# A change to a kernel

A Trainium2 kernel in Tile. Each change is traced through the code before it is run; then its result is given, and at the end why.

## The inputs

From the reference program:

~~~python
D_MODEL = 1024
BATCH = 1
SEQ = 256
DEPTH = 2
CTX_LEN = 256
GRID_W = 64
N_MIXERS = 3
E_BRANCH = 2 * D_MODEL
MLA_HEADS = D_MODEL // 64
MLA_NOPE = 128
MLA_ROPE = 64
MLA_V = 128
MLA_WIDTH = MLA_HEADS * MLA_V
MLA_Q_RANK = D_MODEL // 4
MLA_KV_RANK = D_MODEL // 8
MLA_SPLITS = (MLA_Q_RANK, MLA_Q_RANK + MLA_KV_RANK, MLA_Q_RANK + MLA_KV_RANK + MLA_ROPE)
MLA_IN = MLA_Q_RANK + MLA_KV_RANK + MLA_ROPE + MLA_WIDTH
ROPE_BASE = 10000.0
Q_BLOCK = 128
S5_GROUP = 16
S5_GROUPS = E_BRANCH // S5_GROUP
S5_STATE = 64
S5_CHUNK = 128
DT_MIN = 0.001
DT_MAX = 0.1
CONV_WIDTH = 31
CONV_PAD = CONV_WIDTH // 2
DEEPNORM_ALPHA = (2.0 * DEPTH) ** 0.25
DEEPNORM_BETA = (8.0 * DEPTH) ** -0.25
NORM_EPS = 1e-6
DEPTH_2 = 1
CHUNK = 64
LEFT_CHUNKS = 8
HEAD_DIM = 64
N_HEADS_A = 8
N_HEADS_B = 8
WIDTH_A = N_HEADS_A * HEAD_DIM
WIDTH_B = N_HEADS_B * HEAD_DIM
MAX_REL = 128
N_REL = 2 * MAX_REL + 1
QUERY_BLOCK = 128
D_FF = 2816
CONV_WIDTH_2 = 3
EPS = 1e-6
def setup_inputs(seed=0):
    out = dict(first_inputs(seed))
    for name, value in second_inputs(seed + 1).items():
        if name != "x":
            out[name + "_2"] = value
    return out
def setup_inputs(seed=0):
    import zlib
    import numpy as np
    out = dict(_drawn_inputs(seed))
    spreads = {}
    factors = {'ctx': 8.0,
     'c_ctx': 6.617,
     'b_mod': 8.0,
     'mla_w_in': 2.807,
     'mla_q_norm': 8.0,
     'mla_kv_norm': 8.0,
     'mla_w_uq': 6.922,
     'mla_w_uk': 7.618,
     'mla_w_uv': 2.925,
     'mla_w_out': 3.103,
     's5_w_in': 3.854,
     's5_lam_re': 64.0,
     's5_lam_im': 64.0,
     's5_log_dt': 64.0,
     's5_b_re': 64.0,
     's5_b_im': 64.0,
     's5_c_re': 64.0,
     's5_c_im': 64.0,
     's5_d': 4.21,
     's5_w_glu': 3.796,
     's5_b_glu': 8.0,
     's5_w_out': 3.754,
     'norm1_g_2': 5.758,
     'q_norm_g_2': 8.0,
     'k_norm_g_2': 8.0,
     'rel_bias_2': 3.764,
     'norm2_g_2': 3.782,
     'ffn_conv_b_2': 7.822}
    for name, (base, spread) in spreads.items():
        noise = np.random.default_rng([zlib.crc32(name.encode()), seed]).standard_normal(out[name].shape)
        drawn = base * np.exp(spread * noise) if base else spread * noise
        out[name] = __import__('jax').numpy.asarray(drawn.astype(out[name].dtype))
    for name, factor in factors.items():
        out[name] = (out[name] * factor).astype(out[name].dtype)
    return out
~~~

## The kernel

This version passes the check below. Parts that the changes do not touch are left out, as marked.

~~~python
import math
from contextlib import ExitStack
import numpy as np
import concourse.bass as bass
import concourse.bacc as bacc
import concourse.tile as tile
from concourse import mybir
from concourse.bass_utils import run_bass_kernel_spmd
F32 = mybir.dt.float32
F32R = mybir.dt.float32r
AF = mybir.ActivationFunctionType
ALU = mybir.AluOpType
AX = mybir.AxisListType
PSUM = bass.MemoryType.PSUM
DRAM = bass.MemoryType.DRAM
P = 128
D = 1024
KT = 8
NL = 256
NT = 512
HM = 16
ALPHA = 4.0 ** 0.25
EPS = 1e-6
MLA_SCALE = 192.0 ** -0.5
TWO_PI = 2.0 * math.pi
# ... lines 26 to 29 left out
ROUND = 1.5 * 2.0 ** 23
V_COND, V_BMOD, V_LN, V_NRM, V_QN, V_KVN = 0, 16, 64, 96, 112, 114
V_DSK, V_BGLU, V_QG, V_KG, V_CW, V_CB, V_END = 115, 147, 179, 180, 181, 313, 357
C_ID, C_BLK, C_TRI, C_CAU, C_COS, C_SIN, C_DG, C_END = 0, 128, 256, 384, 512, 768, 1024, 1040
PRE_LATE = 1
SUM_LAST = 2
WARM = (0, 0, 0, 0)
FR = 4
FRT = ("raw", "whi", "wlo", "raw")
FRK = (range(7), range(7, 8))
RAW_TILES = (8, 12, 9, 13, 10, 14, 11, 15)
RAW_TAGS = ("raw", "whi")
RUNS = (4,)
X2A = 4
FILLS = (3, 1, 2, 0, 1, 1, 0, 1, 1, 1, 1)
LNA = True
LNC = 2
NR = 2
TPM = (1, 2, 3, 4)
TOEP = 0
ZGM = 6
PREM = (1, 1, 1, 1, 1, 1, 0, 0)
HLL = False
NAT = (6, 8)
X1L = True
RK = ((0,0,None),(0,0,8),(1,0,None),(1,0,8))
TA = (4, 0, 5, 1, 6, 2, 7, 3)
RQ_AT = 10
ORD = ("p", "d", "s")
KS = (0, 0)
KVP = True
HALVES = ("T0", "K4", 0, "B", 1, "B", 2, "B", 3, "X", "B", "T1")
S5_LATE = 16
LATE_AT = ()
SL1 = 1
SL2 = 1
GREST = 3
KB = 2
FIRST_OUT = 2
GFIRST = 1
GPACE = 12
BOTH = False
UB = True
TZ = 2
S5_EARLY = 10
S5_SPLIT = range(2, 8)
GLU_PLAIN = 3
GLU_EARLY = 6
S5_UNITS = ((0,), (1,), (2,), (3,))
S5_PLAN = [("sums",0),("sums",1,(0,38)),("sums",2,(0,25),(1,25)),("sums",3,(1,25),(2,25)),("direct",0,4),("gates",0,5),("outputs",0,4),("scan",(1,13),(3,13)),("direct",4,8),("gates",5,13),("outputs",4,8),("direct",8,12),("scan",(2,38),(3,38)),("y",0,2),("gates",13,16),("outputs",8,12),("direct",12,16),("scan",(3,12)),("y",2,3),("glu",0,2),("outputs",12,16),("y",3,4),("glu",2,6)]
def _token_order():
    s, c = np.meshgrid(np.arange(4), np.arange(64), indexing="ij")
    return (4 * c + s).reshape(-1)
def _constants():
    tok = _token_order()
    pos_r, pos_c = tok // 64, tok % 64
    inv = np.float32(10000.0) ** (-np.arange(16, dtype=np.float32) / np.float32(16))
    ar = (pos_r[:, None].astype(np.float32) * inv).astype(np.float32)
    ac = (pos_c[:, None].astype(np.float32) * inv).astype(np.float32)
    ang = np.concatenate([ar, ar, ac, ac], axis=1)
    sign = np.concatenate([-np.ones(16), np.ones(16), -np.ones(16), np.ones(16)])
    cos = np.cos(ang.astype(np.float64)).T
    sin = (np.sin(ang.astype(np.float64)) * sign).T
    i = np.arange(P)
    c = np.zeros((P, C_END), np.float32)
    c[:, C_ID:C_ID + P] = np.eye(P)
    c[:, C_BLK:C_BLK + P] = (i[:, None] // 64 == i[None, :] // 64) / 64.0
    c[:, C_TRI:C_TRI + P] = i[:, None] >= i[None, :]
# ... lines 98 to 103 left out
def _feat(v):
    return np.asarray(v).reshape(-1, P).T
def _tiles(w, mb, ks=8):
    k, m = w.shape
    t = w.reshape(k // (P * ks), ks, P, m // mb, mb)
    return np.ascontiguousarray(t.transpose(3, 0, 2, 1, 4)).reshape(-1, P, ks * mb)
# ... lines 110 to 116 left out
    def mod_cols(l, j):
        return a["w_mod"][l][:, j * 512:(j + 1) * 512]
# ... lines 119 to 179 left out
class Builder:
    def __init__(self, tc, A, out, dbg=None):
        self.tc, self.nc, self.A, self.out = tc, tc.nc, A, out
        self.dbg = dbg or {}
        self.n = 0
    def t(self, pool, shape, dt=F32, tag=None, bufs=None):
        self.n += 1
        name = f"{tag or 'x'}_{self.n}"
        return pool.tile(list(shape), dt, name=name, tag=tag or name, bufs=bufs)
    def ps(self, tag="a", shape=(P, 512), dt=F32):
        return self.t(self.psp, shape, dt, tag, {"a": 4, "b": 2, "c": 2}[tag])
    def dump(self, name, ap):
        if name in self.dbg:
            self.nc.sync.dma_start(out=self.dbg[name], in_=ap)
    def mm(self, out, l, r, start, stop):
        self.last = self.ins(self.nc.tensor.matmul(out, l, r, start=start, stop=stop))
    @staticmethod
    def ins(x):
        return getattr(x, "ins", x)
    def mm3(self, out, l, r, start, stop):
        self.mm(out, l[0], r[0], start, False)
        self.mm(out, l[0], r[1], False, False)
        self.mm(out, l[1], r[0], False, stop)
    def split(self, hi, lo, src):
        self.nc.scalar.copy(hi, src)
        return self.tt(lo, src, hi.bitcast(F32), ALU.subtract)
    def stream(self, src, n):
        nc = self.nc
        raw = self.t(self.wp, [P, n], F32, "raw", 3)
        self.load = self.ins(nc.sync.dma_start(out=raw, in_=src))
        hi = self.t(self.wp, [P, n], F32R, "whi", 3)
        lo = self.t(self.wp, [P, n], F32R, "wlo", 3)
        self.split(hi, lo, raw)
        return hi, lo
    def unit(self, name, i, ks, mb):
        hi, lo = self.stream(self.A[name][i], ks * mb)
        v = lambda x: x.rearrange("p (k m) -> p k m", k=ks)
        return v(hi), v(lo)
    def linear(self, ps, name, i0, nu, ks, x, tok, start=True, stop=True, u0=0):
        for u in range(nu):
            hi, lo = self.unit(name, i0 + u, ks, P)
            for k in range(ks):
                kk = (u0 + u) * ks + k
                self.mm3(ps, (hi[:, k], lo[:, k]), (x[0][:, kk, tok], x[1][:, kk, tok]),
                         start and u == 0 and k == 0, stop and u == nu - 1 and k == ks - 1)
    def linear32(self, ps, name, i, x, tok):
        for _ in self.linears32([ps], name, [i], x, tok):
            pass
    def linears32(self, ps, name, ms, x, tok):
        raw = []
        for i in ms:
            raw.append(self.t(self.wp, [P, KT, P], F32, "raw", 3))
            self.nc.sync.dma_start(out=raw[-1].rearrange("p k m -> p (k m)"), in_=self.A[name][i])
        for k in range(KT):
            for w, p in zip(raw, ps):
                self.mm(p, w[:, k], x[:, k, tok], k == 0, k == KT - 1)
            yield
    def tt(self, out, a, b, op):
        return self.ins(self.nc.vector.tensor_tensor(out, a, b, op=op))
    def rstd(self, out, src, eps):
        if self.cols(out) > NL:
            self.nc.scalar.activation(out, src, AF.Ln, bias=eps)
            self.nc.scalar.activation(out, out, AF.Exp, scale=-0.5)
        else:
            self.nc.scalar.activation(out, src, AF.Sqrt, bias=eps)
            self.nc.vector.reciprocal(out, out)
    @staticmethod
    def cols(ap):
        return math.prod(ap.shape[1:])
    def early_table(self, pool, n, after):
        w = self.t(pool, [P, 1], F32, "warm", 1)
        self.nc.scalar.activation(w, after, AF.Ln if n > NL else AF.Sqrt, scale=0.0, bias=self.eps)
    def run(self):
        tc, nc = self.tc, self.nc
        with ExitStack() as es:
            self.cp = es.enter_context(tc.tile_pool(name="cst", bufs=1))
            self.wp = es.enter_context(tc.tile_pool(name="wts", bufs=3))
            self.big = es.enter_context(tc.tile_pool(name="big", bufs=1))
            self.psp = es.enter_context(tc.tile_pool(name="ps", bufs=1, space=PSUM))
            self.dp = es.enter_context(tc.tile_pool(name="dr", bufs=1, space=DRAM))
            self.consts()
            self.scratch()
            pool = lambda n, side=None: tc.tile_pool(name=n, bufs=1, side=side, reuse_waits="tile")
# ... lines 263 to 278 left out
    def s16(self, shape, dt=F32):
        return self.t(self.big, shape, dt, "s16", 5)
# ... lines 281 to 299 left out
    def scratch(self):
        d = lambda shape, n: self.t(self.dp, shape, F32, n)
        self.BTd = d([16, P, 1024], "BTd")
        self.CCd = d([16, P, 1024], "CCd")
        self.Kd = d([P, 16, 112], "Kd")
        self.Td = d([P, 64, 64], "Td")
        self.To = d([P, 64, 64], "To")
        self.FEd = d([P, 2304], "FEd")
        self.LAd = d([P, 24, P], "LAd")
        self.sgd = d([16, P, NL], "sgd")
        self.ud = d([P, 16, 4, P], "ud")
        self.yd = d([P, 16, 4, 64], "yd")
    def mod_steps(self, g):
        nc = self.nc
        ps = self.ps("a")
# ... lines 315 to 335 left out
        yield
    def mod_first(self, hf):
        nc = self.nc
        ps = self.ps("b")
# ... lines 340 to 351 left out
        for b in range(4):
            nc.tensor.transpose(pt[:, b].rearrange("p a b -> p (a b)"), rows[:, b * P:(b + 1) * P], self.ident)
        m = self.mod0.rearrange("p b (j h) r -> p b j h r", h=2)[:, :, :, hf]
        bias = self.vec[:, V_BMOD:V_BMOD + 16].rearrange("p (b j h) -> p b j h", b=4, h=2)[:, :, :, hf]
        self.tt(m, pt[:, :, 0:2, 0:2], bias.unsqueeze(3).to_broadcast([P, 4, 2, 2]), ALU.add)
        self.tt(m, m, pt[:, :, 2:4, 0:2], ALU.add)
        nc.vector.tensor_scalar(m[:, :, 1], m[:, :, 1], 1.0, None, op0=ALU.add)
        yield
    def region1(self, pool):
        self.mods = [self.t(self.cp, [P, 4, 4, 2]) for _ in range(3)]
        self.mod0, self.modg, self.mod1 = self.mods
        with pool("l0t") as self.l0t, pool("keep") as keep:
            with pool("pre0") as pre:
                FE, L4 = self.s5_factors(keep, pre)
                gates = self.mla_in()
                next(gates)
            with pool("pre1") as pre:
                bg = self.s5_pre(FE, self.pre_tiles(pre), 0, S5_EARLY)
                next(bg)
                next(bg)
                next(bg)
                with self.tc.issue_after(self.first_loads):
                    self.nc.sync.dma_start(out=self.FEd[:, :2048], in_=FE.rearrange("p f r g s -> p (f r g s)"))
                    self.nc.sync.dma_start(out=self.FEd[:, 2048:], in_=L4.rearrange("p r g -> p (r g)"))
                for m in range(HM - GREST):
                    next(gates)
                    if m * (S5_EARLY - 3) // GPACE != (m + 1) * (S5_EARLY - 3) // GPACE:
                        next(bg, None)
                for _ in bg:
                    pass
        return gates
    @staticmethod
    def sh(m, kt, r):
        return m[:, kt % 4, kt // 4, r:r + 1]
    @staticmethod
    def sc(m, kt, r):
        return m[:, kt % 4, 2 + kt // 4, r:r + 1]
    def gt(self, l, kt, r):
        return self.modg[:, kt % 4, 2 * l + kt // 4, r:r + 1]
    def rope(self, pool, out, x, tag, bufs=2):
        nc = self.nc
        cos = self.cst[:, C_COS:C_COS + NL]
        sin = self.cst[:, C_SIN:C_SIN + NL]
        r = self.t(pool, [P, NL], F32, tag, bufs)
        nc.vector.stream_shuffle(r, x, [j + 16 if j < 16 else j - 16 for j in range(32)])
        self.tt(r, r, sin, ALU.mult)
        self.tt(out, x, cos, ALU.mult)
        self.tt(out, out, r, ALU.add)
    def mla_in(self):
# ... lines 401 to 405 left out
        al = slice(0, NT)
        def ready(hf):
            kts = range(4 * hf, 4 * hf + 4)
            for kt in kts:
                for r in range(2):
                    sl = slice(r * NL, (r + 1) * NL)
                    nc.vector.tensor_scalar(xT[:, kt, sl], xT[:, kt, sl], self.sc(self.mod0, kt, r), self.sh(self.mod0, kt, r),
                                            op0=ALU.mult, op1=ALU.add)
            for kt in kts:
                self.h_last = self.split(hh[:, kt], hl[:, kt], xT[:, kt])
        def load(hf):
            for kt in range(4 * hf, 4 * hf + 4):
                nc.sync.dma_start(out=xT[:, kt], in_=self.A["xT"][:, kt])
        def half(ps, i, hf, plain=False):
            w = self.A["w_in1"][i][:, 512 * hf:512 * hf + 512]
            if plain:
                raw = self.t(self.wp, [P, 512], F32, "raw", 3)
# ... lines 423 to 425 left out
            for k in range(4):
                kk, c = 4 * hf + k, slice(k * P, (k + 1) * P)
                if plain:
                    self.mm(ps, raw[:, c], xT[:, kk], kk == 0, kk == KT - 1)
                else:
                    self.mm3(ps, (hi[:, c], lo[:, c]), (hh[:, kk], hl[:, kk]), kk == 0, kk == KT - 1)
        self.gates = [self.s16([P, 8, NT]) for _ in range(2)]
        first = [self.ps() for _ in range(4)]
        with self.in_order(*ORD):
            fm = [self.mod_first(hf) for hf in range(2)]
            self.keep_busy(self.ones[256], KS[0])
            for _ in range(4):
                next(fm[0])
                self.keep_busy(self.ones[256], KS[1])
            load(0)
            for op in HALVES:
                if op == "T0":
                    next(fm[0])
                    self.tables()
                    ready(0)
                elif op == "B":
                    next(fm[1])
                elif op[:1] == "K" if isinstance(op, str) else False:
                    self.keep_busy(self.ones[256], int(op[1:]))
                elif op == "X":
                    load(1)
                elif op == "T1":
                    next(fm[1])
                    ready(1)
                else:
                    half(first[op], op, 0, KVP and op == 0)
        mk = lambda shape: (self.t(l0, shape, F32R), self.t(l0, shape, F32R))
        self.ckv = mk([P, NT])
        self.V = mk([P, 4, P])
        self.qn = mk([P, 2, NT])
        self.kr = mk([P, NT])
        tmp = self.t(self.l0t, [P, NT], F32, "ltmp", 5)
        half(first[0], 0, 1, True)
        kv = self.t(self.l0t, [P, NT], F32, "ltmp", 5)
# ... lines 465 to 477 left out
        for j in range(2):
# ... lines 479 to 484 left out
            self.mm(pss, self.ones[256], sq, j == 0, j == 1)
            qs.append(q)
        rs = self.t(self.l0t, [P, NT], F32, "ltmp", 5)
        self.rstd(rs, pss, self.eps)
# ... lines 489 to 492 left out
        ps = first[3]
# ... lines 494 to 501 left out
        for m in range(HM):
            ps = self.ps()
            self.linear(ps, "w_in1", 4 + m, 1, KT, h, al)
            nc.scalar.activation(self.gates[m // 8][:, m % 8], ps, AF.Silu)
            yield
    def mla_heads(self, rest):
# ... lines 508 to 557 left out
            def rotary(ps, x, q, keys, stop):
                self.mm(ps, x[:, q], self.kr[0][:, keys], False, False)
                self.mm(ps, x[:, q], self.kr[1][:, keys], False, stop)
# ... lines 561 to 588 left out
        def values(h):
            pt_l, pt_c = st.pop(("pt", h))
            po = self.ps("a")
            for k in range(4):
                self.mm3(po[:, lat], (self.V[0][:, k], self.V[1][:, k]), (pt_l[0][:, k], pt_l[1][:, k]), k == 0, k == 3)
            for k in range(2):
                self.mm3(po[:, cx], (self.V[0][:, 2 + k], self.V[1][:, 2 + k]), (pt_c[0][:, k], pt_c[1][:, k]), k == 0, k == 1)
            o = pair([P, NT], "o", 2)
            self.split(o[0], o[1], po)
            st["o", h] = o
        def outputs(h):
            if h < 0:
                return
# ... lines 602 to 633 left out
    def softmax(self, pool, ps, n, scale, tag, bufs=2):
        nc = self.nc
        st = self.t(pool, [P, 4], F32, "st", 6)
        p = self.t(pool, [P, n], F32, tag, bufs)
        nc.vector.tensor_reduce(st[:, 0:1], ps, axis=AX.X, op=ALU.max)
        nc.vector.tensor_scalar(st[:, 1:2], st[:, 0:1], -scale, None, op0=ALU.mult)
        nc.scalar.activation(p, ps, AF.Exp, bias=st[:, 1:2], scale=scale, accum_out=st[:, 2:3])
        nc.vector.reciprocal(st[:, 3:4], st[:, 2:3])
        nc.vector.tensor_scalar(p, p, st[:, 3:4], None, op0=ALU.mult)
        return p
    def sums(self, pool, n, mean, tag="q", bufs=2, last=1):
        nc = self.nc
        pm = self.ps("b", (P, n)) if mean else None
# ... lines 647 to 649 left out
        def add(kt, z):
            sq = acc[0] if kt == 0 else self.t(pool, [P, n], F32, tag, bufs)
            nc.scalar.activation(sq, z, AF.Square)
            for i, (p, x) in list(enumerate(((pq, sq), (pm, z))[:1 + mean]))[::-1]:
                if 0 < kt < m:
                    self.tt(acc[i], first[0] if i and kt == 1 else acc[i], x, ALU.add)
                if kt >= m - 1:
                    self.mm(p, self.ones[1024], x if kt >= m else acc[i], kt == m - 1, kt == KT - 1)
            if kt == 0:
                first.append(z)
            if kt == KT - 2:
                self.early_table(pool, n, z[:, 0:1])
        first = []
        return add, pm, pq
    def keep_busy(self, x, n):
        if n:
            ps = self.ps("c", (P, x.shape[1]))
            for _ in range(n):
                self.mm(ps, self.ones[1024], x, True, True)
    def in_order(self, *engines):
        e = mybir.EngineType
        return self.tc.manual_schedule(engines={dict(v=e.DVE, s=e.Activation, g=e.Pool, p=e.PE, d=e.SP)[x] for x in engines})
# ... lines 672 to 702 left out
    def out_first(self):
        self.pp = [self.ps() for _ in range(2)]
        for i in range(2):
            self.linear(self.pp[i], "w_out1", 2 * i, 1, 8, self.acts[0], slice(0, NT), True, False)
    def mla_out(self, pool):
# ... lines 708 to 711 left out
        FE = self.t(tmp, [P, 2, 2, P, 4])
# ... lines 713 to 719 left out
        GB = self.t(tmp, [P, KT, 4])
# ... lines 721 to 725 left out
        def scaled(kt):
            nc.scalar.activation(zG[:, kt, :NL], z[:, kt, :NL], AF.Copy, scale=G[:, kt, 0:1])
            nc.vector.tensor_scalar(zG[:, kt, NL:], z[:, kt, NL:], G[:, kt, 1:2], None, op0=ALU.mult)
# ... lines 729 to 754 left out
        def each(kt):
            b, c = slice(0, NL), slice(NL, NT)
            nc.scalar.activation(z2[:, kt, c], z[:, kt, c], AF.Identity, scale=G[:, kt, 1:2], bias=Bt[:, kt, 1:2])
            self.h1_last = self.ins(nc.vector.tensor_scalar(
                z2[:, kt, b], z[:, kt, b], G[:, kt, 0:1], Bt[:, kt, 0:1], op0=ALU.mult, op1=ALU.add))
        z2 = self.s16([P, KT, NT])
# ... lines 761 to 765 left out
        def extra(i):
            for k in range(KT):
                self.mm(px[:, i], ws[i][:, k], GB[:, k], k == 0, k == KT - 1)
        with self.tc.issue_after(self.last):
            for i, k0, k1 in RK:
                if k1 is None:
# ... lines 772 to 791 left out
        rs, mu = self.layernorm(tmp, z, pm, pq, NT, each, normed)
        for i in range(len(NAT), NR):
            normed(rs, mu, i)
        room.close()
        for kt in range(KT):
            with self.tc.issue_after(self.h1_last) if X1L else ExitStack():
                nc.scalar.activation(self.x1[:, kt], z[:, kt, :NL], AF.Identity, scale=lng(0, kt), bias=lnb(0, kt))
        z = z2
        self.h1 = z
        self.dump("x1", self.x1)
    def s5_factors(self, keep, pre):
        nc = self.nc
        FE = self.t(keep, [P, 2, 2, P, 4])
        Fm, Em = FE[:, 0], FE[:, 1]
        lam = self.t(pre, [P, 3, P])
        nc.sync.dma_start(out=lam, in_=self.A["lam"])
        new = lambda: self.t(pre, [P, P], F32, "sp", 14)
        ts = lambda o, i, a, b, p, q: nc.vector.tensor_scalar(o, i, a, b, op0=p, op1=q)
        re, dt, x, th = new(), new(), new(), new()
# ... lines 811 to 820 left out
        ts(d, em, -1.0, 1.0, ALU.mult, ALU.add)
        nc.vector.reciprocal(d, d)
        nc.vector.scalar_tensor_tensor(em, em, 2.0, d, op0=ALU.mult, op1=ALU.mult)
        n = new()
        ts(n, th, 1.0 / TWO_PI, None, ALU.mult, ALU.bypass)
        ts(n, n, ROUND, None, ALU.add, ALU.bypass)
        ts(n, n, -ROUND, None, ALU.add, ALU.bypass)
        for cw in (CW1, CW2, CW3):
            nc.vector.scalar_tensor_tensor(th, n, -cw, th, op0=ALU.mult, op1=ALU.add)
        ts(th, th, -3.1415925, 3.1415925, ALU.max, ALU.min)
        s2, c2 = new(), new()
        half = self.t(pre, [P, 1])
        nc.gpsimd.memset(half, math.pi / 2)
        nc.scalar.activation(s2, th, AF.Sin, scale=0.5)
        nc.scalar.activation(c2, th, AF.Sin, scale=0.5, bias=half)
        sn, cm = new(), new()
        nc.vector.scalar_tensor_tensor(sn, s2, 2.0, c2, op0=ALU.mult, op1=ALU.mult)
        nc.vector.scalar_tensor_tensor(cm, s2, -2.0, s2, op0=ALU.mult, op1=ALU.mult)
        Lp = self.t(pre, [P, 2, 4, P])
        ts(s2, cm, 1.0, None, ALU.add, ALU.bypass)
        self.tt(Lp[:, 0, 0], ex, s2, ALU.mult)
        self.tt(Lp[:, 1, 0], ex, sn, ALU.mult)
        nr = new()
        self.tt(nr, em, s2, ALU.mult)
        self.tt(nr, nr, cm, ALU.add)
        ni = Lp[:, 1, 0]
        t1, t2 = new(), new()
        self.cmul(pre, Lp[:, :, 1:2], Lp[:, :, 0], Lp[:, :, 0:1])
        self.cmul(pre, Lp[:, :, 2:4], Lp[:, :, 1], Lp[:, :, 0:2])
        Q = self.t(pre, [P, 2, 4, P])
        self.tt(t1, re, re, ALU.mult)
        self.tt(t2, im, im, ALU.mult)
        self.tt(d, t1, t2, ALU.add)
        nc.vector.reciprocal(d, d)
        self.tt(t1, nr, re, ALU.mult)
        self.tt(t2, ni, im, ALU.mult)
        self.tt(t1, t1, t2, ALU.add)
        self.tt(Q[:, 0, 0], t1, d, ALU.mult)
        self.tt(t1, ni, re, ALU.mult)
        self.tt(t2, nr, im, ALU.mult)
        self.tt(t1, t1, t2, ALU.subtract)
        self.tt(Q[:, 1, 0], t1, d, ALU.mult)
        self.cmul(pre, Q[:, :, 1:4], Q[:, :, 0], Lp[:, :, 0:3])
        f, b = slice(0, 64), slice(64, 128)
        gs = lambda x: x.rearrange("p s g -> p g s")
        def tables():
            for ri in range(2):
                nc.scalar.copy(Em[f, ri], gs(Lp[f, ri]))
                nc.scalar.copy(Em[b, ri], gs(Lp[b, ri, ::-1]))
            for ri in range(2):
                nc.gpsimd.tensor_copy(Fm[f, ri], gs(Q[f, ri, ::-1]))
                nc.gpsimd.tensor_copy(Fm[b, ri], gs(Q[b, ri]))
            nc.scalar.copy(L4, Lp[:, :, 3])
        L4 = self.t(keep, [P, 2, P])
        self.tables = tables
        return FE, L4
    def cmul(self, pool, o, a, b):
        k, n = b.shape[2], b.shape[3]
        t = [self.t(pool, [P, 2, 3, n], F32, "cm", 2)[:, :, :k] for _ in range(2)]
        for j in range(2):
            x = a[:, j].unsqueeze(1).unsqueeze(1).to_broadcast([P, 2, k, n])
            self.tt(t[j], x, b[:, ::-1] if j else b, ALU.mult)
        self.tt(o[:, 0], t[0][:, 0], t[1][:, 0], ALU.subtract)
        self.tt(o[:, 1], t[0][:, 1], t[1][:, 1], ALU.add)
    def s5_steps(self, pool):
        nc = self.nc
        cur = self.t(pool, [P, 2, P])
        nc.gpsimd.dma_start(out=cur.rearrange("p r g -> p (r g)"), in_=self.FEd[:, 2048:])
        for l in range(6):
            LA = self.t(pool, [P, 4, P], F32, "LA", 2)
            nc.scalar.copy(LA[:, 0:2], cur)
# ... lines 892 to 898 left out
    def pre_tiles(self, pool):
        bufs = dict(bc=2, bt=3, Bp=2, BT=2, sk=2)
        return lambda tag, shape: self.t(pool, shape, F32, tag, bufs.get(tag, 1))
    def late_tiles(self, A, B):
        off, at = dict(FE=(A, 0, 1), Bp=(A, 2048, 1), bt=(A, 3072, 2), zc=(B, 0, 1), Ks=(B, 1792, 1), zb=(B, 2240, 1),
                       bc=(B, 2752, 2), sk=(B, 3776, 2)), {}
        def new(tag, shape):
            if tag in ("BT", "CC"):
                return self.t(self.wp, shape, F32, {"BT": "whi", "CC": "wlo"}[tag], 3)
            T, o, bufs = off[tag]
            n = math.prod(shape[1:])
            i = at[tag] = (at.get(tag, -1) + 1) % bufs
            v = T[:, o + i * n:o + i * n + n]
            names = "abcde"[:len(shape) - 1]
            return v.rearrange("p (%s) -> p %s" % (" ".join(names), " ".join(names)),
                               **{c: d for c, d in zip(names, shape[1:])})
        return new
    def s5_pre(self, FE, new, sb0, sb1):
        nc = self.nc
        Fm, Em = FE[:, 0], FE[:, 1]
        f, b = slice(0, 64), slice(64, 128)
        zb = new("zb", [P, 2, 8, 32])
        zc = new("zc", [P, 8, 2, 112])
        for z in (zb, zc):
            nc.gpsimd.memset(z, 0.0)
        for sb in range(sb0, sb1):
            bc = new("bc", [P, 4, 8, 16])
            nc.gpsimd.dma_start(out=bc.rearrange("p a b c -> p a (b c)"), in_=self.A["bc"][sb])
            g = slice(8 * sb, 8 * sb + 8)
            fac = lambda T, ri: T[:, ri, g].unsqueeze(2).to_broadcast([P, 8, 16, 4])
            val = lambda j: bc[:, j].unsqueeze(3).to_broadcast([P, 8, 16, 4])
            tmp = lambda: new("bt", [P, 8, 64])
            Bt = new("Bp", [P, 2, 8, 64])
            Bp = Bt.rearrange("p r g (i s) -> p r g s i", s=4)
            CC = new("CC", [P, 8, 2, 64])
            at = lambda x: x.rearrange("p g (o t) -> p g o t", t=4)
            for j, T, o in ((0, Fm, lambda ri: Bt[:, ri]), (2, Em, lambda ri: CC[:, :, ri])):
                with self.tc.issue_after(self.h_last) if sb >= PRE_LATE else ExitStack():
                    m1, m2 = tmp(), tmp()
                    self.tt(at(m1), fac(T, 0), val(j), ALU.mult)
# ... lines 939 to 945 left out
                    else:
                        nc.vector.scalar_tensor_tensor(o(1), m1, -1.0, m2, op0=ALU.mult, op1=ALU.subtract)
            with self.tc.issue_after(self.first_loads) if sb < 2 else ExitStack():
                (nc.sync if sb < 2 else nc.gpsimd).dma_start(
                    out=self.CCd[sb], in_=CC.rearrange("p g r c -> p (g r c)"))
            BT = new("BT", [P, 4, 2, P])
            for q in range(2):
                pt = self.ps("c", (P, 2, 2, P))
                for e in range(2):
                    pr = 2 * q + e
                    for ri in range(2):
                        src = Bt[:, ri, 2 * pr:2 * pr + 2].rearrange("p g x -> p (g x)")
                        nc.tensor.transpose(pt[:, e, ri], src, self.ident)
                nc.scalar.copy(BT[:, 2 * q:2 * q + 2], pt)
            nc.scalar.dma_start(out=self.BTd[sb], in_=BT.rearrange("p a b c -> p (a b c)"))
# ... lines 961 to 989 left out
    def s5_toeplitz(self, sb0, sb1, part=range(8)):
        Kv = self.Kd.rearrange("(q j) i c -> j i q c", j=2)
        q = slice(4 * sb0, 4 * sb1)
        for j in range(2):
            for s in range(4):
                if 4 * j + s not in part:
                    continue
                r = 64 * j + s
                self.nc.gpsimd.dma_start(out=self.Td[r:r + 61:4, q], in_=Kv[j, :, q, 16 * (3 - s):16 * (3 - s) + 64])
    def s5(self):
# ... lines 1000 to 1032 left out
        def place(m, ps):
            u = self.t(l1, [P, 4, 2, 64], F32, "Ub", 2) if UB else self.t(self.wp, [P, 4, 2, 64], F32, "wlo", 3)
            nc.scalar.copy(u, ps.rearrange("p (r s c) -> p s r c", r=2, s=4))
            nc.scalar.dma_start(out=self.ud[8 * m:8 * m + 8].rearrange("g i s c -> (g i) (s c)"),
                                in_=u.rearrange("p s r c -> p (s r c)"))
            take_back(m)
        def take_back(m):
            U[m] = self.t(l1, [P, 4, 2, 64], F32, "U", 4)
            self.u_read = self.ins(nc.gpsimd.dma_start(out=U[m].rearrange("p q r c -> p q (r c)"),
                                                       in_=udr[:, 4 * m:4 * m + 4]))
        def chunk_sums(m):
            un, od = unit[m // 4], m % 2
            w = 32 * len(S5_UNITS[un])
            m0 = 4 * S5_UNITS[un][0]
            if m == m0:
                Sl[un] = [(late.pop(0) if late else self.s16([P, 4096])).rearrange("p (n r w) -> p n r w", r=2, w=w)
                          for _ in S5_UNITS[un]]
            if not od:
                Sc["x"] = self.t(l1, [P, 64, 2, 16], F32, "Sc", 2)
            S = Sc["x"]
            BT = self.t(self.wp, [P, 4, 2, P], F32, "whi", 3)
            nc.sync.dma_start(out=BT.rearrange("p a b c -> p (a b c)"), in_=self.BTd[m])
            ev = lambda x: x.rearrange("p q r c -> p c r q")
            for q in range(0, 4, 2):
                pS = [self.ps("a", (P, 2, 2, 2, 64)) for _ in range(2)]
                for e in range(2):
                    for ri in range(2):
                        for d, s in ((f, 1), (b, -1)):
                            for j in range(2):
                                rw = slice(64 * j, 64 * j + 64)
                                self.mm(pS[j][d, e, ri], BT[rw, q + e, ri, d], U[m][rw, q + e, :, ::s], True, True)
                for j in range(2):
                    g0 = 2 * q + j
# ... lines 1066 to 1074 left out
            LA = self.t(l1, [P, 24, 16], F32, "LA", 2)
            nc.gpsimd.dma_start(out=LA, in_=self.LAd[:, :, 8 * m - 8:8 * m + 8])
            for l in range(6):
                w, n = 1 << l, 32 >> l
                yield from self.scan_tree(S[:, w - 1::2 * w], S[:, 2 * w - 1::2 * w], LA[:, 4 * l:4 * l + 4], n)
            nc.vector.tensor_copy(Sl[un][0][:, 0, :, 8 * (m - m0) - 8:8 * (m - m0) + 8], S[:, 63])
        def scan(un):
            prev = Sl[un][0][:, 0]
            g0, w = 32 * S5_UNITS[un][0], 32 * len(S5_UNITS[un])
            n = 2048 // w
            for k in range(1, 64):
                cur = Sl[un][k // n][:, k % n]
                yield from self.scan_step(prev, cur, LA0[:, :, g0:g0 + w], w)
                prev = cur
        def direct(m):
# ... lines 1090 to 1094 left out
            T = Tz[m % TZ]
# ... lines 1096 to 1098 left out
            for q in range(4):
                self.mm(py[:, q], T[:, q], Ul[:, q], m % 2 == 0 and q == 0, False)
            pys[m] = pys["x"]
        def outputs(m):
            un = unit[m // 4]
            S, m0 = Sl[un], 4 * S5_UNITS[un][0]
            CC = self.t(self.wp, [P, 8, 2, 64], F32, "wlo", 3)
            nc.sync.dma_start(out=CC.rearrange("p a b c -> p (a b c)"), in_=self.CCd[m])
            if m % 2 == 0:
                pys["b"] = self.ps("a", (P, 2, 4, 64))
            py, pb = pys.pop(m), pys["b"]
            for q in range(4):
                for ri in range(2):
                    for j in range(2):
                        g = 2 * q + j
                        for x, D in enumerate(S):
                            n = D.shape[1]
                            o = slice(64 * j, 64 * j + 64), m % 2, q
                            end = m % 2 == 1 and q == 3 and ri == 1
                            v = D[:, :, ri, 8 * (m - m0) + g]
                            self.mm(py[o][:, n * x:n * x + n], CC[f, g, ri], v[f], False, end)
                            self.mm(pb[o][:, 64 - n * x - n:64 - n * x], CC[b, g, ri], v[b, ::-1],
                                    m % 2 == 0 and q == 0 and ri == 0 and x == 0, end)
            done[m] = self.last
            if m % 2:
                Y = self.t(l1, [P, 8, 64], F32, "Yb", 2)
                nc.scalar.copy(Y, pb.rearrange("p m q c -> p (m q) c"))
                self.tt(Y, py.rearrange("p m q c -> p (m q) c"), Y, ALU.add)
                nc.scalar.dma_start(out=ydw[:, 4 * m - 4:4 * m + 4], in_=Y)
        def gate(m):
            ps = self.ps("b", (P, NL))
            self.linear32(ps, "w_u", 16 + m, self.h1, lat)
            sg = self.t(l1, [P, NL], F32, "sg", 2)
            nc.scalar.activation(sg, ps, AF.Silu)
            nc.scalar.dma_start(out=self.sgd[m], in_=sg)
        def activate(b):
            if b == 0:
                self.y = self.s16([P, 16, NL], F32R), self.s16([P, 16, NL], F32R)
            y = y32[:, 4 * b:4 * b + 4]
            nc.gpsimd.dma_start(out=y, in_=self.yd[32 * b:32 * b + 32].rearrange("(i g) o t c -> (g o) i (t c)", i=4))
            nc.scalar.activation(y, y, AF.Gelu_apprx_tanh)
            with self.tc.issue_after(self.step_last):
                for i in range(4):
                    self.split(self.y[0][:, 4 * b + i], self.y[1][:, 4 * b + i], y[:, i])
        def glu(m, k0=0, k1=KT, after=None):
            if k0 == 0:
                self.pp.append(self.ps("a" if m < 4 else "b", (P, 2, NL)))
            pp = self.pp[m]
            if m < GLU_PLAIN:
                if k0 == 0:
                    self.raws = [self.t(self.wp, [P, KT, P], F32, "raw", 3) for _ in range(2)]
                    for e in range(2):
                        nc.sync.dma_start(out=self.raws[e].rearrange("p k m -> p (k m)"), in_=self.A["w_glu"][4 * m + 2 * e])
                with self.tc.issue_after(done[after]) if after is not None else ExitStack():
                    for k in range(k0, k1):
                        for e in range(2):
                            self.mm(pp[:, e], self.raws[e][:, k], y32[:, k], k == 0 and e == 0, False)
            else:
                for e in range(2):
                    self.linear(pp[:, e], "w_glu", 4 * m + 2 * e, 1, 8, self.y, lat, e == 0, False)
        def sums(m0, m1):
            for m in range(m0, m1):
                if NR <= m + 2 < 16:
                    inputs(m + 2)
                for sb, at in LATE_AT:
                    if at == m:
                        if sb < 16:
                            next(bg)
                        else:
                            self.s5_toeplitz(TOEP, 16)
                if S5_LATE == 16 and m in TPM:
                    with self.tc.issue_after(self.u_read):
                        i = TPM.index(m)
                        n = 8 // len(TPM)
                        self.s5_toeplitz(0, 16, range(n * i, n * i + n))
                yield from chunk_sums(m)
# ... lines 1175 to 1177 left out
        def kernel(m):
            q = slice(4 * m, 4 * m + 4)
            a = self.t(l1, [P, 4, 64], F32, "Ul", 3)
            o = self.t(l1, [P, 4, 64], F32, "Ysb", 2)
            with self.tc.issue_after(self.u_read):
                nc.gpsimd.dma_start(out=a, in_=self.Td[:, q])
            nc.scalar.copy(o.rearrange("p q (o t) -> p q t o", t=4), a.rearrange("p q (t o) -> p q t o", t=4))
            nc.scalar.dma_start(out=self.To[:, q], in_=o)
        def take(it, n=1):
            for _ in range(n):
                next(it, None)
        def turns(parts):
            for k in range(3 * max([n for _, n in parts], default=0)):
                for blk, n in parts:
                    if k < 3 * n:
                        take(s[blk])
                        yield
        unit = {b: un for un, bs in enumerate(S5_UNITS) for b in bs}
        s = [scan(un) for un in range(len(S5_UNITS))]
        late = [self.s16([P, 4096]) for _ in range(3)]
        bg = iter(())
        if S5_LATE < 16:
            new = self.late_tiles(*late[1:])
            FE = new("FE", [P, 2, 2, P, 4])
            nc.gpsimd.dma_start(out=FE.rearrange("p f r g s -> p (f r g s)"), in_=self.FEd[:, :2048])
            bg = self.s5_pre(FE, new, S5_LATE, 16)
        for m in range(NR):
            take_back(m)
        for m in range(NR, 2):
            inputs(m)
        self.pp = []
        y32 = None
        with ExitStack() as es:
            for what, *x in S5_PLAN:
                if what == "order":
                    es.enter_context(self.in_order("p"))
                elif what in ("direct", "outputs", "gates", "y", "glu"):
                    if what == "y" and y32 is None:
                        y32 = self.t(l1, [P, 16, NL], F32, "hl", 1)
                    if len(x) > 2:
                        glu(x[0], *x[2:])
                        continue
                    for m in range(*x):
                        dict(direct=direct, outputs=outputs, gates=gate, y=activate, glu=glu)[what](m)
                else:
                    steps = x[what == "sums":]
                    n, ops = turns(steps), 3 * sum(k for _, k in steps)
                    if what == "sums":
                        for i, _ in enumerate(sums(4 * x[0], 4 * x[0] + 4)):
                            take(n, ops * (i + 1) // 48 - ops * i // 48)
                    take(n, 999)
    def scan_tree(self, a, d, lam, n):
        t = self.t(self.l1, [P, 32, 2, 2, 16], F32, "sc", 1)[:, :n]
        for x in range(2):
            self.tt(t[:, :, x], lam[:, 2 * x:2 * x + 2].unsqueeze(1).to_broadcast([P, n, 2, 16]),
                    a[:, :, x].unsqueeze(2).to_broadcast([P, n, 2, 16]), ALU.mult)
            yield
        for i in range(2):
            self.tt(d, d, t[:, :, i], ALU.add)
            yield
    def scan_step(self, a, d, lam, w):
        t = self.t(self.l1, [P, 2, 2, w], F32, f"ss{w}", 2)
        self.tt(t, lam.rearrange("p (x r) g -> p x r g", x=2), a.unsqueeze(2).to_broadcast([P, 2, 2, w]), ALU.mult)
        yield
        for i in range(2):
            self.step_last = self.tt(d, d, t[:, i], ALU.add)
            yield
    def s5_glu(self):
# ... lines 1246 to 1269 left out
        self.raw = self.s16([P, KT, NL + 2])
        G = self.raw[:, :, NL:]
# ... lines 1272 to 1287 left out
    def norms(self, z, add, pm, pq):
# ... lines 1289 to 1294 left out
        def run(n):
            for _ in range(n):
                while products and next(products[0], self) is self:
                    products.pop(0)
        def keep(k):
            o = stage[k // 2][:, k % 2]
            nc.scalar.copy(o, self.raws[k])
            self.raws[k] = o
# ... lines 1303 to 1306 left out
        S, M, R = self.stat
# ... lines 1308 to 1361 left out
    def raw_product(self, j, tag):
        ps = self.ps("a", (P, NL + 2))
        raw = self.t(self.wp, [P, KT, P], F32, tag, 3)
        self.nc.sync.dma_start(out=raw.rearrange("p k m -> p (k m)"), in_=self.A["w_qk"][j])
        self.raws.append(ps)
        for k in range(KT):
            self.mm(ps, raw[:, k], self.raw[:, k], k == 0, k == KT - 1)
            yield
# ... lines 1370 to 1388 left out
    def block2_attn(self):
# ... lines 1390 to 1410 left out
        V = lambda tt, ab, m: (vh[:, tt, ab, 128 * m:128 * m + 128], vl[:, tt, ab, 128 * m:128 * m + 128])
# ... lines 1412 to 1426 left out
        def stick_scores(h):
            rw, m = rows(h), h // 2
            ps = self.ps("b", (P, 384))
            self.mm3(ps[:, 0:256], two(qk, 12 + m, rw, s0), two(qk, 8 + m, rw, lat), True, False)
            self.mm(ps[:, 0:128], tri[:, 2], neg, False, True)
            self.mm3(ps[:, c1], two(qk, 12 + m, rw, s1), two(qk, 8 + m, rw, s1), True, False)
            self.mm(ps[:, c1], tri[:, 2], neg, False, True)
            nc.scalar.copy(zb[:, h], ps)
            nc.scalar.activation(sp[:, h], zb[:, h], AF.Abs)
            self.exp_last = self.ins(nc.scalar.activation(sp[:, h], sp[:, h], AF.Exp, scale=-1.0))
# ... lines 1437 to 1465 left out
        def norms():
            self.rstd(rqk, rqk, self.eps)
            for m in range(4):
                nc.vector.scalar_tensor_tensor(ka[:, m], ka[:, m], gn, rk[:, m], op0=ALU.mult, op1=ALU.mult)
                self.split(qh[:, 4 + m], ql[:, 4 + m], ka[:, m])
        def gate(m):
            ps = self.ps("a", (P, NL))
            self.linear(ps, "w_gate", m, 1, KT, hn, lat)
            nc.scalar.activation(gp[m // 8][:, m % 8], ps, AF.Tanh, scale=0.5)
        def mix(ab, h, w):
            rw, m = rows(h), h // 2
            po = self.ps("a", (P, NL))
            self.mm3(po, V(0, ab, m), (w[0][:, 0:256], w[1][:, 0:256]), True, False)
            self.mm3(po[:, s1], V(1, ab, m), (w[0][:, c1], w[1][:, c1]), False, True)
            self.split(oh[rw, ab, m], ol[rw, ab, m], po[rw])
# ... lines 1481 to 1531 left out
        def heads(fn, fill):
            hs = [fn(h) for h in range(8)]
            for i in range(10):
                for h in (i, i - 1, i - 2):
                    if 0 <= h < 8:
                        next(hs[h])
                fill(i)
# ... lines 1539 to 1557 left out
        def more(n):
            for f in fill[:n]:
                f()
            del fill[:n]
# ... lines 1562 to 1565 left out
        for m in range(4):
            gate(m)
        def gates(i):
            for m in range(4 + 12 * i // 10, 4 + 12 * (i + 1) // 10):
                gate(m)
# ... lines 1571 to 1573 left out
        for mm in range(4):
            W = [self.unit("w_br", 2 * mm + ab, 4, 256) for ab in range(2)]
# ... lines 1576 to 1639 left out
def _build(arrays, dbg=()):
    nc = bacc.Bacc("TRN2", target_bir_lowering=False, num_devices=1)
    A = {k: nc.dram_tensor(f"in_{k}", v.shape, F32, kind="ExternalInput").ap() for k, v in arrays.items()}
    out = nc.dram_tensor("out_x", (D, NL), F32, kind="ExternalOutput").ap()
    dv = {k: nc.dram_tensor(f"dbg_{k}", s, F32, kind="ExternalOutput").ap() for k, s in dict(dbg).items()}
    with tile.TileContext(nc, schedule_with_timeline_sim=True) as tc:
        Builder(tc, A, out, dv).run()
    return nc
def kernel(**inputs):
    arrays = _layout({k: v for k, v in inputs.items() if not k.startswith("cv_")})
    nc = _build(arrays)
    r = run_bass_kernel_spmd(nc, [{f"in_{k}": v for k, v in arrays.items()}], core_ids=[0])
    got = r.results[0]["out_x"]
    return np.ascontiguousarray(got.T).reshape(1, NL, D)
~~~

## The check

Each version is built for the chip and then run in the instruction-level simulator with its race detector on. The run must end, and the outputs must be finite and agree with the reference within bounds. A version can fail by a data race, a semaphore race, a deadlock, NaN or inf, wrong values, a read of memory that it has not written, or a refusal by the build. The simulator fills memory that was never written with NaN and refuses most reads of bytes that still belong to an earlier tile. Tile gives a tile its slot at its first write; tiles of one tag take their slots in the order in which the code first writes them, while other ready work may be reordered; a deadlock over slots is found when the kernel is built.

## Change 1, to the kernel above

~~~diff
--- before.py
+++ after.py
@@ -58,7 +58,7 @@
 ORD = ("p", "d", "s")
 KS = (0, 0)
 KVP = True
-HALVES = ("T0", "K4", 0, "B", 1, "B", 2, "B", 3, "X", "B", "T1")
+HALVES = ("T0", "K4", 0, "B", 1, "F", "B", 2, "B", 3, "X", "B", "T1")
 S5_LATE = 16
 LATE_AT = ()
 SL1 = 1
@@ -75,8 +75,8 @@
 S5_SPLIT = range(2, 8)
 GLU_PLAIN = 3
 GLU_EARLY = 6
-S5_UNITS = ((0,), (1,), (2,), (3,))
-S5_PLAN = [("sums",0),("sums",1,(0,38)),("sums",2,(0,25),(1,25)),("sums",3,(1,25),(2,25)),("direct",0,4),("gates",0,5),("outputs",0,4),("scan",(1,13),(3,13)),("direct",4,8),("gates",5,13),("outputs",4,8),("direct",8,12),("scan",(2,38),(3,38)),("y",0,2),("gates",13,16),("outputs",8,12),("direct",12,16),("scan",(3,12)),("y",2,3),("glu",0,2),("outputs",12,16),("y",3,4),("glu",2,6)]
+S5_UNITS = ((0, 1), (2, 3))
+S5_PLAN = [("sums",0),("sums",1),("sums",2,(0,30)),("gates",0,5),("sums",3,(0,33)),("direct",0,4),("gates",5,10),("outputs",0,4),("scan",(1,20)),("direct",4,8),("gates",10,14),("outputs",4,8),("scan",(1,20)),("direct",8,12),("gates",14,16),("y",0,2),("scan",(1,23)),("direct",12,16),("glu",0,2),("outputs",8,12),("y",2,3),("glu",2,4),("outputs",12,16),("y",3,4),("glu",4,6)]
 def _token_order():
     s, c = np.meshgrid(np.arange(4), np.arange(64), indexing="ij")
     return (4 * c + s).reshape(-1)
@@ -441,8 +441,10 @@
             for op in HALVES:
                 if op == "T0":
                     next(fm[0])
-                    self.tables()
+                    self.tables(0)
                     ready(0)
+                elif op == "F":
+                    self.tables(1)
                 elif op == "B":
                     next(fm[1])
                 elif op[:1] == "K" if isinstance(op, str) else False:
@@ -836,7 +838,7 @@
         sn, cm = new(), new()
         nc.vector.scalar_tensor_tensor(sn, s2, 2.0, c2, op0=ALU.mult, op1=ALU.mult)
         nc.vector.scalar_tensor_tensor(cm, s2, -2.0, s2, op0=ALU.mult, op1=ALU.mult)
-        Lp = self.t(pre, [P, 2, 4, P])
+        Lp = self.t(pre, [P, 2, P, 4]).rearrange("p r g s -> p r s g")
         ts(s2, cm, 1.0, None, ALU.add, ALU.bypass)
         self.tt(Lp[:, 0, 0], ex, s2, ALU.mult)
         self.tt(Lp[:, 1, 0], ex, sn, ALU.mult)
@@ -847,7 +849,7 @@
         t1, t2 = new(), new()
         self.cmul(pre, Lp[:, :, 1:2], Lp[:, :, 0], Lp[:, :, 0:1])
         self.cmul(pre, Lp[:, :, 2:4], Lp[:, :, 1], Lp[:, :, 0:2])
-        Q = self.t(pre, [P, 2, 4, P])
+        Q = self.t(pre, [P, 2, P, 4]).rearrange("p r g s -> p r s g")
         self.tt(t1, re, re, ALU.mult)
         self.tt(t2, im, im, ALU.mult)
         self.tt(d, t1, t2, ALU.add)
@@ -863,14 +865,16 @@
         self.cmul(pre, Q[:, :, 1:4], Q[:, :, 0], Lp[:, :, 0:3])
         f, b = slice(0, 64), slice(64, 128)
         gs = lambda x: x.rearrange("p s g -> p g s")
-        def tables():
+        def tables(hf):
             for ri in range(2):
-                nc.scalar.copy(Em[f, ri], gs(Lp[f, ri]))
-                nc.scalar.copy(Em[b, ri], gs(Lp[b, ri, ::-1]))
-            for ri in range(2):
-                nc.gpsimd.tensor_copy(Fm[f, ri], gs(Q[f, ri, ::-1]))
-                nc.gpsimd.tensor_copy(Fm[b, ri], gs(Q[b, ri]))
-            nc.scalar.copy(L4, Lp[:, :, 3])
+                if hf:
+                    nc.scalar.copy(Fm[f, ri], gs(Q[f, ri, ::-1]))
+                    nc.scalar.copy(Fm[b, ri], gs(Q[b, ri]))
+                else:
+                    nc.scalar.copy(Em[f, ri], gs(Lp[f, ri]))
+                    nc.scalar.copy(Em[b, ri], gs(Lp[b, ri, ::-1]))
+            if hf:
+                nc.scalar.copy(L4, Lp[:, :, 3])
         L4 = self.t(keep, [P, 2, P])
         self.tables = tables
         return FE, L4
@@ -1129,14 +1133,15 @@
             ps = self.ps("b", (P, NL))
             self.linear32(ps, "w_u", 16 + m, self.h1, lat)
             sg = self.t(l1, [P, NL], F32, "sg", 2)
-            nc.scalar.activation(sg, ps, AF.Silu)
+            self.gate_last = self.ins(nc.scalar.activation(sg, ps, AF.Silu))
             nc.scalar.dma_start(out=self.sgd[m], in_=sg)
         def activate(b):
             if b == 0:
                 self.y = self.s16([P, 16, NL], F32R), self.s16([P, 16, NL], F32R)
             y = y32[:, 4 * b:4 * b + 4]
             nc.gpsimd.dma_start(out=y, in_=self.yd[32 * b:32 * b + 32].rearrange("(i g) o t c -> (g o) i (t c)", i=4))
-            nc.scalar.activation(y, y, AF.Gelu_apprx_tanh)
+            with self.tc.issue_after(self.gate_last):
+                nc.scalar.activation(y, y, AF.Gelu_apprx_tanh)
             with self.tc.issue_after(self.step_last):
                 for i in range(4):
                     self.split(self.y[0][:, 4 * b + i], self.y[1][:, 4 * b + i], y[:, i])
~~~

### Trace

**Step 1. The diff, hunk by hunk.**
- `HALVES` gains `"F"` between `"B"` and `2`.
- `S5_UNITS` becomes `((0, 1), (2, 3))`, and `S5_PLAN` is rewritten. This touches the `s16` tiles of `Sl`, tag `ss64` in place of `ss32`, PSUM tag `"a"` (4 buffers), and the order of `direct`, `outputs`, `gates`, `y` and `glu`.
- `tables` takes an argument; `"F"` calls `tables(1)`.
- `Lp` and `Q` are allocated `[P, 2, P, 4]` and viewed as `p r s g`.
- The copies to `Fm` move from GpSimd to ScalarE; the `L4` copy goes into the second half.
- `gate_last` records the last Silu, and the Gelu is issued after it.

**Step 2. Are the tables still complete before use?** `tables(0)` writes both `Em` halves for `ri` 0 and 1. `tables(1)` writes both `Fm` halves and `L4`. Each call occurs once in `HALVES`, and the first `next(gates)` runs through the loop before `s5_pre` reads `FE`. ScalarE may read and write SBUF. The second half is recorded inside `in_order`, after column tile 1, and needs only `Q`, which VectorE finished in `s5_factors`. Every byte has a writer.

**Step 3. The views.** `Lp[:, 0, 0]` is `[P, 128]` with step 4. `cmul` reads `b.shape[2], b.shape[3]`, which for `Lp[:, :, 0:2]` are 2 and 128, as before. `gs(Lp[f, ri])` is `[64, 128, 4]`, now contiguous. The byte count is unchanged and partitions stay in dimension 0, so this closes.

**Step 4. Does the wider unit index correctly?** `w = 64`, so `"p (n r w)"` over 4096 gives n = 32, with two tiles per unit. For `m = 1, m0 = 0` the closing copy writes columns `0:16`; for `m = 7`, columns `48:64`; for `m = 15, m0 = 8`, `48:64`. In `scan`, `n = 2048 // 64 = 32`: k = 1 uses tile 0 row 1, k = 32 uses tile 1 row 0, k = 63 uses tile 1 row 31. In `outputs`, x = 0 fills `py` columns 0:32 and `pb` columns 32:64; x = 1 fills 32:64 and 0:32. Part of `chunk_sums` is left out and is not judged.

**Step 5. Scan counts.** A step yields three times and `turns` takes `3*n`. Unit 0 gets 30 + 33 = 63; unit 1 gets 20 + 20 + 23 = 63. Unit 0 starts after `sums` 1, and unit 1 after `sums` 3. `outputs` 0 follows all 63 steps of unit 0, and `outputs` 8 follows all 63 of unit 1.

**Step 6. Do the `s16` slots suffice?** There are five. `Sl` takes the three `late` tiles plus one new one; `h1` is the fifth. `self.y` needs two at `("y",0,2)`. By then gates 0 to 15 and outputs 0 to 7 are recorded, so `h1` and both tiles of unit 0 can be released without needing `y`. Three slots can come free for two tiles.

**Step 7. The new Gelu edge.** `gate_last` at `y` 0 is the Silu of gate 15, recorded earlier. The Silu needs nothing from `y`, so the edge runs forward and adds no cycle.

**Step 8. Who holds PSUM tag `"a"` late in the plan?** `ps` gives it `{"a": 4, "b": 2, "c": 2}`. `glu` runs `self.pp.append(self.ps("a" if m < 4 else "b", (P, 2, NL)))`, so m = 0 to 3 each take an `"a"` slot. `outputs` takes one per even m: `pys["b"] = self.ps("a", (P, 2, 4, 64))`. The tag of `py` in `direct` is left out; the count below assumes none of it is in `"a"`.

- `("glu",0,2)`: `pp[0]`, `pp[1]`; two held.
- `("outputs",8,12)`: `pb` for 8 and for 10; each is released after the add into `Y`.
- `("glu",2,4)`: `pp[2]`, `pp[3]` take those two slots; four held.
- `("outputs",12,16)`: `pb` for m = 12 needs a fifth.

**Step 9. Can any `pp` be released before `outputs(12)`?** `glu` covers only the first half of the contraction: `for k in range(k0, k1)` with KT = 8, or `linear(..., 1, 8, self.y, lat, e == 0, False)`. Both leave `stop` False. `self.y` has 16 feature tiles, so tiles 8 to 15 must still be added to each `pp`; the finishing code in `s5_glu` is left out, but it is called after `s5` and a complete result needs those tiles. Tiles 12 to 15 are written by `activate(3)`, which reads `self.yd[96:128]`. Their writer is `nc.scalar.dma_start(out=ydw[:, 4 * m - 4:4 * m + 4], in_=Y)` for m = 13 and 15, where `Y` is copied from `pb`.

The ring is: `pb` of 12 waits for a `pp` slot; the `pp` waits for `y` tiles 12 to 15; those wait for `Y`; `Y` waits for `pb` of 12.

**Step 10. Could reordering put `pb` of 12 first?** `pp[2]` and `pp[3]` are first written earlier in the code, and tiles of one tag keep that order. `pp[2]` reads `y32` tiles 0 to 7 and `pp[3]` reads `self.y` tiles 0 to 7, both from `y` blocks 0 and 1, which do not depend on outputs 12. Nothing lets `pb` overtake them. The old plan had only `("glu",0,2)` before `("outputs",12,16)`, leaving two slots for `pb`; `("glu",2,6)` came last, after `("y",3,4)`. The PSUM bank count offers no slack: 4 + 2 + 2 uses all eight banks, which the Trainium skill's PSUM page gives as the total per partition.

**Step 11. The `py` order.** `("direct",12,16)` now precedes `("outputs",8,12)`, so four `py` tiles are asked for where the old plan kept two. If their hidden tag has two buffers, the later two must wait for outputs 8 to 11. That is only another possible stall and is not needed for the finding.

**Step 12. Weighing.** The table split, views, scan indices and Gelu edge all close. The slot ring on tag `"a"` follows from printed allocations and does not depend on timing. It should be met while the build assigns slots, ahead of any simulated value. The forecast is a deadlock between `pb` of `outputs(12)` and the four held `pp` accumulators.

Verdict before the run: it deadlocks (chance of passing: 4 in 100).

### Result

The version deadlocked.

~~~text
DeadlockException: Deadlock detected!
Tile raw_1611_9079 (needed by I-9080, InstDMACopy from kernel.py::209) is waiting for a slot of tag 'raw' of pool 'wts' (bufs=3); all of that tag's slots are held by raw_1601_8988, raw_1604_9018, raw_1608_9049.
Tile a_1593_8705 (needed by I-8707, InstMatmult from kernel.py::195) is waiting for a slot of tag 'a' of pool 'ps' (bufs=4); all of that tag's slots are held by a_1568_8295, a_1571_8316, a_1582_8621, a_1585_8642.
Tile wlo_1598_8907 (needed by I-8908, InstDMACopy from kernel.py::1110) is waiting for a slot of tag 'wlo' of pool 'wts' (bufs=3); all of that tag's slots are held by wlo_1592_8703, wlo_1594_8770, wlo_1596_8840.
If the tiles on a line above must be live at the same time, raise bufs= for their tag or give some of them another tag.
  line 1655, in kernel: nc = _build(arrays)
  line 1650, in _build: with tile.TileContext(nc, schedule_with_timeline_sim=True) as tc:
~~~

## Why change 1 failed

Another version passed the same check. Against the failing version:

~~~diff
--- before.py
+++ after.py
@@ -74,6 +74,7 @@
 S5_EARLY = 10
 S5_SPLIT = range(2, 8)
 GLU_PLAIN = 3
+GLU_B = (2, 3)
 GLU_EARLY = 6
 S5_UNITS = ((0, 1), (2, 3))
 S5_PLAN = [("sums",0),("sums",1),("sums",2,(0,30)),("gates",0,5),("sums",3,(0,33)),("direct",0,4),("gates",5,10),("outputs",0,4),("scan",(1,20)),("direct",4,8),("gates",10,14),("outputs",4,8),("scan",(1,20)),("direct",8,12),("gates",14,16),("y",0,2),("scan",(1,23)),("direct",12,16),("glu",0,2),("outputs",8,12),("y",2,3),("glu",2,4),("outputs",12,16),("y",3,4),("glu",4,6)]
@@ -1118,7 +1119,7 @@
                         for x, D in enumerate(S):
                             n = D.shape[1]
                             o = slice(64 * j, 64 * j + 64), m % 2, q
-                            end = m % 2 == 1 and q == 3 and ri == 1
+                            end = m % 2 == 1 and q == 3 and ri == 1 and x == len(S) - 1
                             v = D[:, :, ri, 8 * (m - m0) + g]
                             self.mm(py[o][:, n * x:n * x + n], CC[f, g, ri], v[f], False, end)
                             self.mm(pb[o][:, 64 - n * x - n:64 - n * x], CC[b, g, ri], v[b, ::-1],
@@ -1147,7 +1148,7 @@
                     self.split(self.y[0][:, 4 * b + i], self.y[1][:, 4 * b + i], y[:, i])
         def glu(m, k0=0, k1=KT, after=None):
             if k0 == 0:
-                self.pp.append(self.ps("a" if m < 4 else "b", (P, 2, NL)))
+                self.pp.append(self.ps("b" if m in GLU_B else "a", (P, 2, NL)))
             pp = self.pp[m]
             if m < GLU_PLAIN:
                 if k0 == 0:
~~~

The message says that `a_1593_8705` waits for a slot of tag `'a'` (bufs=4), whose slots are held by 1568, 1571, 1582 and 1585. Counting `self.t` calls identifies them as `pp[0]` to `pp[3]`; 1592 is the `CC` of `outputs(12)` and 1593 its `pb`.

The new plan puts `("glu",2,4)` before `("outputs",12,16)`, and `self.ps("a" if m < 4 else "b", ...)` gives each of these accumulators an `"a"` slot. Every `glu` matmul here has stop False and covers feature tiles 0 to 7. The rest needs tiles 12 to 15, which `activate(3)` reads from `yd` after `Y` of m = 13 and 15. `Y` needs `pb`, which needs a slot.

The other two lines follow from it, likely: `CC` of m = 12, 13 and 14 hold `'wlo'`, so that of 15 waits, and the splits of `glu(4)` and `glu(5)` keep `'raw'` full.

In the first kernel the same tag line was safe because only `("glu",0,2)` preceded `("outputs",12,16)`.

The repair, `GLU_B = (2, 3)` with `"b" if m in GLU_B else "a"`, leaves two `"a"` slots for `pb` and moves `pp[4]` and `pp[5]` to `"a"` after them. It cures the cycle. The hunk with `x == len(S) - 1` changes only the stop flag passed to the matmuls of `outputs` and touches no slot. The deciding rule is the slot order of one tag with the printed code.

On a chip. The build stops while the instructions are being ordered, so no program exists and nothing reaches a chip.

The trace in hindsight. Steps 8 to 10 decided it: four accumulators held, a fifth `"a"` tile needed, and order within a tag barring overtaking. The message's tile numbers match that count exactly. Three details are false. Step 1 puts `"F"` between `"B"` and `2`, but the diff inserts it between `1` and the second `"B"`. Step 8 says that each `pb` is released after the add into `Y`, but its last reader is the copy `nc.scalar.copy(Y, pb...)`; the add reads `py`. Step 2 says the second half "needs only `Q`"; `tables(1)` also runs `nc.scalar.copy(L4, Lp[:, :, 3])`, so it needs `Lp` as well, which is likewise written in `s5_factors`.

Step 8 assumed that no `py` in `"a"` counted, resting on left-out lines of `direct`; the message's four holders, all `glu` accumulators, confirm that none held a slot then. Step 11's second stall, four `py` tiles wanted, rested on a hidden tag: the passing version keeps the same plan order, so that order does not itself deadlock. Step 9 leaned on the left-out finishing code of `s5_glu`.

To carry over. When a plan moves the opening of long accumulations ahead of other work, count the slots of their tag held until the accumulation ends, and check whether work needed to end them takes a slot of that same tag.
